# A change to a kernel

A Trainium2 kernel in raw Bass. Each change is traced through the code before it is run; then its result is given, and at the end why.

## The inputs

From the reference program:

~~~python
D_MODEL = 1024
BATCH = 1
SEQ = 256
DEPTH = 2
CHUNK = 64
N_A_LAYERS = DEPTH // 2
N_B_LAYERS = DEPTH - N_A_LAYERS
HEAD_DIM = 64
SB_HEADS = D_MODEL // HEAD_DIM
SB_BLOCK = 128
SW_Q_HEADS = D_MODEL // HEAD_DIM
SW_KV_HEADS = max(1, SW_Q_HEADS // 8)
SW_WINDOW = 128
SW_WINDOW_CHUNKS = SW_WINDOW // CHUNK
ROPE_THETA = 10000.0
N_GROUPS = 4
EXPERTS_PER_GROUP = 8
TOP_K_IN_GROUP = 2
EXPERT_FF = D_MODEL // 2
RMS_EPS = 1e-6
NEG_INF = -1e30
kernel_name = "yoco_stickbreak_swa_sink_hmoe"
_drawn_inputs = setup_inputs
def setup_inputs(seed: int = 0) -> dict:
    key = jax.random.key(seed)
    ks = jax.random.split(key, 20)
    f32 = jnp.float32
    D, NA, NB, L = D_MODEL, N_A_LAYERS, N_B_LAYERS, DEPTH
    G, Eg, F = N_GROUPS, EXPERTS_PER_GROUP, EXPERT_FF
    def nrm(k, shape, scale):
        return jax.random.normal(k, shape, f32) * scale
    def gain(k, shape):
        return 1.0 + 0.02 * jax.random.normal(k, shape, f32)
    sb_w = SB_HEADS * HEAD_DIM
    q_w = SW_Q_HEADS * HEAD_DIM
    kv_w = 2 * SW_KV_HEADS * HEAD_DIM
    return {
        "x": jax.random.normal(ks[0], (BATCH, SEQ, D), f32),
        "a_norm": gain(ks[1], (NA, D)),
        "a_w_qkv": nrm(ks[2], (NA, D, 3 * sb_w), D ** -0.5),
        "a_w_o": nrm(ks[3], (NA, sb_w, D), sb_w ** -0.5),
        "kv_norm": gain(ks[4], (D,)),
        "kv_w": nrm(ks[5], (D, kv_w), D ** -0.5),
        "b_norm": gain(ks[6], (NB, D)),
        "b_w_q": nrm(ks[7], (NB, D, q_w), D ** -0.5),
        "b_sinks": nrm(ks[8], (NB, SW_Q_HEADS), 0.5),
        "b_w_o": nrm(ks[9], (NB, q_w, D), q_w ** -0.5),
        "ffn_norm": gain(ks[10], (L, D)),
        "moe_w_group": nrm(ks[11], (L, D, G), D ** -0.5),
        "moe_b_group": nrm(ks[12], (L, G), 0.01),
        "moe_w_router": nrm(ks[13], (L, D, G, Eg), D ** -0.5),
        "moe_b_router": nrm(ks[14], (L, G, Eg), 0.01),
        "moe_w_gate": nrm(ks[15], (L, G, Eg, D, F), D ** -0.5),
        "moe_w_up": nrm(ks[16], (L, G, Eg, D, F), D ** -0.5),
        "moe_w_down": nrm(ks[17], (L, G, Eg, F, D), F ** -0.5),
        "final_norm": gain(ks[18], (D,)),
    }
def setup_inputs(seed=0):
    import zlib
    import numpy as np
    out = dict(_drawn_inputs(seed))
    spreads = {}
    factors = {'kv_norm': 3.284,
     'b_norm': 7.267,
     'b_sinks': 8.0,
     'moe_b_router': 3.561,
     'final_norm': 2.909}
    for name, (base, spread) in spreads.items():
        noise = np.random.default_rng([zlib.crc32(name.encode()), seed]).standard_normal(out[name].shape)
        drawn = base * np.exp(spread * noise) if base else spread * noise
        out[name] = __import__('jax').numpy.asarray(drawn.astype(out[name].dtype))
    for name, factor in factors.items():
        out[name] = (out[name] * factor).astype(out[name].dtype)
    return out
~~~

## The kernel

This version passes the check below. Parts that the changes do not touch are left out, as marked.

~~~python
from contextlib import ExitStack
import numpy as np
import concourse.bass as bass
from concourse import mybir
F32 = mybir.dt.float32
BF16 = mybir.dt.bfloat16
I32 = mybir.dt.int32
U32 = mybir.dt.uint32
ALU = mybir.AluOpType
ACT = mybir.ActivationFunctionType
AX = mybir.AxisListType
P = 128
SEQ, D = 256, 1024
T = SEQ // P
KD = D // P
DH = 64
# ... lines 17 to 21 left out
NG, NE = 4, 8
# ... lines 23 to 26 left out
CAP = 32
QUAD = P // CAP
RING = 12
SLOT = 4096
SLOTS_GROUP = 3 * NE
N_A, N_B = 8, 5
WARM_START = 6
WARM_LAST = (3, 3, 3)
# ... lines 35 to 39 left out
A_ID = 0
# ... lines 41 to 53 left out
SCR_A, SCR_B = 8, 4
# ... lines 55 to 75 left out
    first = np.zeros((P, SLOT), np.float32)
# ... lines 77 to 82 left out
    both = np.stack([in_slots(gate, slice(None)), in_slots(up, slice(None))], 3)
    both = both.reshape(NG, NE, P, 2, 2, KD // 2, FF).transpose(0, 1, 4, 2, 3, 5, 6)
    last = in_slots(down, slice(None)).reshape(NG, NE, 1, P, SLOT)
    both = both.reshape(NG, NE, 2, P, SLOT)
    return np.concatenate([both, last], 2).reshape(NG * SLOTS_GROUP, P, SLOT)
def small_parameters(a_norm, ffn_norm, kv_norm, b_norm, w_group, w_router, b_group, b_router, sinks):
# ... lines 89 to 92 left out
    for l in range(2):
        r = np.zeros((P, KD, NLOG), np.float32)
        r[:, :, 0:NG] = in_slots(w_group[l], slice(None))
        r[:, :, NPAD:] = in_slots(np.asarray(w_router[l]).reshape(D, EXP), slice(None))
        a[:, A_ROUTER + KD * NLOG * l:A_ROUTER + KD * NLOG * (l + 1)] = r.reshape(P, KD * NLOG)
        b = a[:, A_BIAS + NLOG * l:A_BIAS + NLOG * (l + 1)]
        b[:, NG:NPAD] = -3.0e38
        b[:, 0:NG] = b_group[l]
# ... lines 101 to 104 left out
def shape_constants(a):
# ... lines 106 to 109 left out
    half = DH // 2
    inv = np.float32(10000.0) ** (-np.arange(half, dtype=np.float32) / np.float32(half))
# ... lines 112 to 116 left out
    a[:, A_IOTA:A_IOTA + CAP] = np.arange(CAP)
    a[:, A_THR:A_THR + N_THR] = CAP * (1 + np.arange(N_THR))
def build(nc, x, small_in, w_a, w_moe0, w_b, w_moe1, final_norm, out):
    w_moe = (w_moe0, w_moe1)
    ctx = ExitStack()
    with ctx:
        def sb(name, shape, dt=F32):
            return ctx.enter_context(nc.sbuf_tensor(name, shape, dt))
        def sem(name):
            return ctx.enter_context(nc.semaphore(name))
        ring = sb("ring", [P, RING, SLOT])
        h = sb("h", [P, T, D])
        xT = sb("xT", [P, KD, SEQ])
        oT = sb("oT", [P, KD, SEQ])
        par = sb("par", [P, N_FIXED])
        sil = sb("sil", [P, 2, P])
        hT = sb("hT", [P, 2, P])
        counting = sb("counting", [P, 2, P], BF16)
        member = sb("member", [P, T, EXP], BF16)
# ... lines 136 to 142 stand in the diff
        ps = ctx.enter_context(nc.psum_tensor("ps", [P, 8, 512], F32))
        ident = par[:, A_ID:A_ID + P]
        gain = par[:, A_GAIN:A_GAIN + N_GAIN * KD].rearrange("p (i k) -> p i k", i=N_GAIN)
        wr = par[:, A_ROUTER:A_BIAS].rearrange("p (l k n) -> p l k n", l=2, k=KD)
        rbias = par[:, A_BIAS:N_FIXED].rearrange("p (l n) -> p l n", l=2)
        iota = par[:, A_IOTA:A_IOTA + CAP]
        xTkv = oT
        xg = xT
        def cutter(flat, size):
            at = [0]
            def cut(n):
                at[0] += n
                assert at[0] <= size
                return flat[:, at[0] - n:at[0]]
            return cut
        cut = cutter(ring[:, SCR_A:SCR_A + 2, :].rearrange("p b n -> p (b n)"), 2 * SLOT)
        v_rows = cut(T * D).rearrange("p (t n) -> p t n", t=T)
        qT = cut(2 * SEQ).rearrange("p (b q) -> p b q", b=2)
        kT = cut(2 * SEQ).rearrange("p (b k) -> p b k", b=2)
        za = cut(4 * 3 * P).rearrange("p (b a n) -> p b a n", b=2, a=2)
        sp = za
        wA = cut(4 * 3 * P).rearrange("p (b a n) -> p b a n", b=2, a=2)
        tri = cut(N_TRI)
        ntri, nones, strict, capc = (tri[:, P * i:P * (i + 1)] for i in range(4))
        maskc = strict
        cut = cutter(ring[:, SCR_B:SCR_B + 2, :].rearrange("p b n -> p (b n)"), 2 * SLOT)
        q_rows = cut(T * D).rearrange("p (t n) -> p t n", t=T)
        kdup = cut(KVH * SEQ).rearrange("p (h k) -> p h k", h=KVH)
        vwin = cut(3 * P).rearrange("p (w n) -> p w n", w=3)
        pB = cut(2 * PAIRS * P).rearrange("p (b m k) -> p b m k", b=2, m=PAIRS)
        qbd = cut(PAIRS * 2 * P).rearrange("p (m c a q) -> p m c a q", m=PAIRS, c=2, a=2)
        angles_sinks = cut(N_ROPE)
        sinks = angles_sinks[:, C_SINK:N_ROPE]
        mxB, nmxB, sumB, esB = (cut(2 * PAIRS).rearrange("p (b m) -> p b m", b=2) for _ in range(4))
        kr = pB[:, 0, 0:4, :].rearrange("p m k -> p (m k)").rearrange("p (r n) -> p r n", r=2)
        k2 = oT[:, 0:2, :].rearrange("p t n -> p (t n)").rearrange(
            "p (t h a d) -> p t h a d", t=T, h=KVH, a=2)
        ropes = oT[:, 2:6, :].rearrange("p t n -> p (t n)").rearrange("p (b n) -> p b n", b=2)
        pT = xT[:, :, :].rearrange("p k n -> p (k n)").rearrange(
# ... lines 182 to 191 stand in the diff
        esel = tiny(T * 8).rearrange("p (t n) -> p t n", t=T)
        goh = tiny(T * NG).rearrange("p (t n) -> p t n", t=T)
        gexp = tiny(T * NG).rearrange("p (t n) -> p t n", t=T)
        gsum = tiny(T)
        oh = tiny(2 * T * NE).rearrange("p (r t n) -> p r t n", r=2, t=T)
        prod = tiny(T * EXP).rearrange("p (t g e) -> p t g e", t=T, g=NG)
        e2 = tiny(T)
        w12 = tiny(2 * T).rearrange("p (r t) -> p r t", r=2)
        wsum = tiny(T * NE).rearrange("p (t n) -> p t n", t=T)
        msum = tiny(T * NE).rearrange("p (t n) -> p t n", t=T)
# ... lines 202 to 208 stand in the diff
        landed = [sem(f"landed{i}") for i in range(RING)]
        freed = sem("freed")
        x_in = [sem(f"x_in{t}") for t in range(T)]
        const_in = sem("const_in")
        params_in = sem("params_in")
        tri_in = sem("tri_in")
        rope_in = sem("rope_in")
        prepared = sem("prepared")
# ... lines 217 to 222 stand in the diff
        out_done = sem("out_done")
        xt_psum = sem("xt_psum")
        xt_act = sem("xt_act")
# ... lines 226 to 270 left out
        selt_psum = sem("selt_psum")
        selt_done = sem("selt_done")
# ... lines 273 to 276 left out
        silu_done = sem("silu_done")
        hact_done = sem("hact_done")
        ht_psum = sem("ht_psum")
# ... lines 280 to 287 stand in the diff
        block = ctx.enter_context(nc.Block())
        WO_BANKS = ((0, 1, 2, 3), (7, 2, 3, 7))
        PER = [[MOE_AT[l].count(b) for b in range(RING)] for l in range(2)]
# ... lines 291 to 294 left out
        def wait_a(eng, i):
            eng.wait_ge(landed[A_AT[i]], 16)
        def wait_b(eng, i, its):
            b = B_AT[i]
            eng.wait_ge(landed[b], its * (16 * PER[0][b]) + 16 * (IN_A[b] + 1))
        def wait_m(eng, layer, s, its, lit):
            b = MOE_AT[layer][s]
            here = 16 * (IN_A[b] + layer * IN_B[b] + MOE_AT[layer][0:s].count(b) + 1)
            if layer == 0:
# ... lines 304 to 309 stand in the diff
            elif n % 2:
# ... lines 311 to 318 stand in the diff
                    lit = g if r is None else eng.snap(r * NG + g)
                    group(g, eng.snap(lit + before), lit)
            if peel:
                group(0, before, 0)
                groups(1, None)
                eng.wait_ge(routed, layer + 1)
                n = eng.value_load(npass[0:1, layer:layer + 1], min_val=1, max_val=SEQ // CAP)
                with eng.If(n > 1):
                    with eng.Fori(1, n) as r:
                        groups(0, r)
                with eng.Else():
                    eng.nop()
                return n
            bound = eng.alloc_register(f"bound{layer}")
            eng.reg_mov(bound, 1)
            with nc.Fori(0, bound, engines=[eng.engine]) as r:
                groups(0, r)
                eng.wait_ge(routed, layer + 1)
                n = eng.value_load(npass[0:1, layer:layer + 1], min_val=1, max_val=SEQ // CAP)
                eng.reg_mov(bound, n)
            return n
        @block.sync
        def _(sp_):
            def load(b, src, its=0, used=0, n=SLOT):
                if isinstance(its, int):
                    if its * SLOTS_GROUP + used:
                        sp_.wait_ge(freed, its * SLOTS_GROUP + used)
                else:
                    sp_.wait_ge(freed, its * SLOTS_GROUP + used)
                sp_.dma_start(slot(b)[:, 0:n], src[:, 0:n]).then_inc(landed[b], 16)
# ... lines 349 to 351 left out
            half = SLOT // 2
            sp_.dma_start(slot(0)[:, 0:half], w_a[0, :, 0:half]).then_inc(first_in, 16)
            sp_.dma_start(slot(0)[:, half:SLOT], w_a[0, :, half:SLOT]).then_inc(landed[0], 16)
# ... lines 355 to 359 left out
            def load_group(layer, g, its, lit):
                for s in range(SLOTS_GROUP):
# ... lines 362 to 364 left out
                    src = w_moe[layer][bass.ds(g * SLOTS_GROUP + s, 1)].rearrange("a p n -> (a p) n")
                    load(MOE_AT[layer][s], src, its, used)
            def load_layer(layer, before):
                return passes(sp_, layer, before,
                              lambda g, its, lit: load_group(layer, g, its, lit), peel=True)
            n1 = load_layer(0, 0)
            its = sp_.snap(n1 * NG)
            for i in range(N_B):
                load(B_AT[i], w_b[i], its, MOE_AT[0].index(B_AT[i]) + 1, KD * 256 if i == 0 else SLOT)
                if i == 2:
                    sp_.wait_ge(freed, its * SLOTS_GROUP + MOE_AT[0].index(SCR_B + 1) + 1)
                    sp_.dma_start(angles_sinks, small_in[:, A_ROPE:N_SMALL]).then_inc(rope_in, 16)
            n2 = load_layer(1, its)
            sp_.wait_ge(freed, sp_.snap((n1 + n2) * NG) * SLOTS_GROUP + N_B + 1 + 1)
            sp_.dma_start(fgain, bc(final_norm.rearrange("(a n) -> a n", a=1), 0, P)
                          ).then_inc(fgain_in, 16)
            for i in range(2 * T):
                t, r = i // 2, slice(D // 2 * (i % 2), D // 2 * (i % 2 + 1))
# ... lines 383 to 386 left out
        def _(pool):
# ... lines 388 to 390 left out
            nc.gpsimd.memset(qT[:, :, :], 0.0).then_inc(zeroed, 1)
            pool.wait_ge(zeroed, 1)
            def norm(n):
# ... lines 394 to 399 stand in the diff
                    nc.gpsimd.tensor_tensor(ss[:, 2, one], ss[:, 1, one], expo[:, :],
                                            ALU.pow).then_inc(rstd_done, 1)
            def free(done, count):
                pool.wait_ge(done, count)
                pool.sem_inc(freed, 1)
            def free_experts(layer, before):
                pool.wait_ge(counted, layer + 1)
                nc.gpsimd.tensor_copy(npass[:, layer:layer + 1], cnt[:, 1:2]).then_inc(routed, 1)
                def free_group(g, it, lit):
                    for e in range(NE):
                        for done in (gu_half, gu_psum, y_psum):
                            free(done, it * NE + (e + 1))
# ... lines 412 to 418 left out
            for l, gi in enumerate((1, 4)):
                nc.gpsimd.tensor_tensor(wr[:, l, :, :], wr[:, l, :, :],
                                        bc(gain[:, gi, :].unsqueeze(2), 2, NLOG), ALU.mult)
            pool.wait_ge(tri_in, 16)
            nc.gpsimd.tensor_copy(counting[:, 0, :], strict)
            nc.gpsimd.tensor_scalar(counting[:, 1, :], nones, -1.0, None, ALU.mult).then_inc(prepared, 1)
# ... lines 425 to 430 left out
            n1 = free_experts(0, 0)
# ... lines 432 to 434 left out
            for i in range(4):
                t, half = i // 2, i % 2
                pool.wait_ge(rope_dve, i + 1)
                r = q_rows[:, t, 512 * half:512 * (half + 1)]
                nc.gpsimd.tensor_tensor(r, r, ropes[:, half, :], ALU.add).then_inc(rope_done, 1)
# ... lines 440 to 447 left out
            norm(3)
            free_experts(1, pool.snap(n1 * NG))
            norm(4)
# ... lines 451 to 467 stand in the diff
                act.wait_ge(xt_psum, T * n + t + 1)
                for gi, dst in gains:
                    src = ps[:, 2 * t, :].rearrange("p (k q) -> p k q", k=4)
                    if gi is None:
                        last = nc.scalar.activation(dst[:, 0:4, P * t:P * (t + 1)], src, ACT.Copy)
                        continue
                    for k in range(4):
                        last = nc.scalar.activation(dst[:, k, P * t:P * (t + 1)], src[:, k, :], ACT.Copy,
                                                    scale=gain[:, gi, k:k + 1])
                last.then_inc(xt_act, 1)
            nc.scalar.memzero(idx8[:, 0, 0, 0:1]).then_inc(y_act, 1)
            for t in range(T):
                square(0, t)
# ... lines 481 to 484 left out
            def qk_store(m):
# ... lines 486 to 489 left out
                nc.scalar.activation(qT[:, b, :], ps[:, b, 0:SEQ], ACT.Copy, scale=SCALE)
                nc.scalar.activation(kT[:, b, :], ps[:, b, SEQ:2 * SEQ], ACT.Copy).then_inc(qk_done, 1)
# ... lines 492 to 513 left out
            def moe(layer, before):
                gi = 1 + 3 * layer
                for t in range(T):
                    square(1 + 2 * layer, t)
                    store_transposed(1 + 2 * layer, t, [(None, xT)])
                act.wait_ge(gsub_done, 2 * layer + 1)
                nc.scalar.activation(gexp[:, :, :], gexp[:, :, :], ACT.Exp).then_inc(gexp_done, 1)
                act.wait_ge(gsub_done, 2 * layer + 2)
                nc.scalar.activation(e2, e2, ACT.Exp).then_inc(gexp_done, 1)
                def group(g, it, lit):
                    for k in range(KD):
                        act.wait_ge(xg_psum, it * KD + (k + 1))
                        nc.scalar.activation(xg[:, k, :], ps[:, B_XG[k % 2], 0:NE * CAP], ACT.Copy,
# ... lines 527 to 535 stand in the diff
                                             ).then_inc(silu_done, 1)
# ... lines 537 to 554 stand in the diff
                square(2, t)
            act.wait_ge(zeroed, 2)
            def store_q(i):
                act.wait_ge(qt_psum, i + 1)
                t, m0 = i // 2, 4 * (i % 2)
                nc.scalar.activation(qbd[0:DH, m0:m0 + 4, :, 0, :],
                                     ps[0:DH, i, :].rearrange("p (m c q) -> p m c q", m=4, c=2),
                                     ACT.Copy, scale=SCALE).then_inc(qt_act, 1)
            def exp_scores(c):
# ... lines 564 to 570 left out
                for m in range(PAIRS):
                    nc.scalar.activation(pB[:, b, m, 0:w],
                                         ps[:, 2 - 2 * b + m // 4, P * (m % 4):P * (m % 4) + w], ACT.Exp,
                                         bias=nmxB[:, b, m:m + 1], accum_out=sumB[:, b, m:m + 1])
                nc.scalar.activation(esB[:, b, :], esB[:, b, :], ACT.Exp).then_inc(p_exp, 1)
            def store_pT(c):
# ... lines 577 to 579 left out
                for i in range(2):
                    last = nc.scalar.activation(
                        pT[:, c % 2, 4 * i:4 * i + 4, :].rearrange("p m n -> p (m n)"),
                        ps[:, 4 + i, :], ACT.Copy)
# ... lines 584 to 591 left out
            store_q(3)
            exp_scores(2)
            exp_scores(3)
# ... lines 595 to 602 stand in the diff
            def link(ins):
                chain[0] += 1
                ins.then_inc(vchain, 1)
# ... lines 606 to 609 left out
                return chain[0]
            V = nc.vector
            def store_transposed(n, gains):
                for t in range(T):
                    dve.wait_ge(xt_psum, T * n + t + 1)
                    for gi, dst in gains:
                        src = ps[:, 2 * t + 1, :].rearrange("p (k q) -> p k q", k=4)
                        d = dst[:, 4:8, P * t:P * (t + 1)]
                        if gi is None:
                            last = V.tensor_copy(d, src)
# ... lines 620 to 626 stand in the diff
                                ).then_inc(xn_done, 1)
            dve.wait_ge(const_in, 16)
            store_transposed(0, [(0, xT)])
            for i in range(4):
                t, half = i % 2, i // 2
                dve.wait_ge(v_psum, i + 1)
                V.tensor_copy(v_rows[:, t, 512 * half:512 * (half + 1)], ps[:, 4 + i, :]).then_inc(v_done, 1)
# ... lines 634 to 637 left out
            for i in range(PAIRS + 3):
# ... lines 639 to 651 left out
                if 0 <= i - 1 < PAIRS:
# ... lines 653 to 656 left out
                    link(V.scalar_tensor_tensor(out=sp[:, b, :, :], in0=zb[:, :, 0:384], scalar=0.0,
                                                in1=za[:, b, :, :], op0=ALU.max, op1=ALU.add))
                    for a in range(2):
                        dg = sp[:, b, a, :].rearrange("p (k n) -> p k n", k=3)[:, 0::2, :]
                        last = V.tensor_tensor(dg, dg, both(maskc), ALU.mult)
# ... lines 662 to 666 left out
            def add_attention(layer, i):
                r = slice(512 * (i % 2), 512 * (i % 2 + 1))
                dve.wait_ge(wo_psum, 4 * layer + i + 1)
                V.tensor_tensor(h[:, i // 2, r], h[:, i // 2, r], ps[:, WO_BANKS[layer][i], :], ALU.add
# ... lines 671 to 675 left out
            def route(layer):
# ... lines 677 to 707 left out
                summed = mark(V.tensor_reduce(gsum, gexp[:, :, :], AX.X, ALU.add))
# ... lines 709 to 714 left out
                dve.wait_ge(vchain, summed)
# ... lines 716 to 732 left out
                for r in range(2):
                    last = V.tensor_tensor(oh[:, r, :, :], oh[:, r, :, :],
                                           spread(w12[:, r, :].unsqueeze(2), NE), ALU.mult)
# ... lines 736 to 738 left out
                mark(V.tensor_tensor(rank[:, :, :], rank[:, :, :],
                                     ps[:, 5, 0:T * EXP].rearrange("p (t n) -> p t n", t=T), ALU.add))
                dve.wait_ge(vchain, weighted)
                weights = mark(V.tensor_tensor(wsum[:, :, :], oh[:, 0, :, :], oh[:, 1, :, :], ALU.add))
                fullest = mark(V.reduce_max(cnt[:, 0:1], ps[:, 5, T * EXP:(T + 1) * EXP], AX.X))
# ... lines 744 to 746 left out
                V.tensor_scalar(thr[:, 0:N_THR], par[:, A_THR:A_THR + N_THR], cnt[:, 0:1], 1.0,
                                ALU.is_lt, ALU.add, accum_out=cnt[:, 1:2]).then_inc(counted, 1)
                dve.wait_ge(vchain, placed)
            def moe(layer, before):
                store_transposed(1 + 2 * layer, [(None, xT)])
                route(layer)
                def group(g, it, lit):
                    cols = bass.ds(g * NE, NE)
                    def by_expert(rows):
                        return rows.rearrange("p (e s) -> p e s", e=NE)
                    def chosen_rows():
                        for t in range(T):
                            last = V.tensor_tensor(by_expert(selg[:, t, :]), bc(iota.unsqueeze(1), 1, NE),
                                                   bc(rank[:, t, cols].unsqueeze(2), 2, CAP), ALU.is_equal)
                        return last
                    chosen_rows().then_inc(sel_done, 1)
                    dve.wait_ge(sel_done, it * 2 + 1)
                    for t in range(T):
                        last = V.tensor_scalar(selg[:, t, :], selg[:, t, :], ss[:, 2, t:t + 1], None,
                                               ALU.mult)
                    last.then_inc(selg_done, 1)
                    dve.wait_ge(xg_psum, it * KD + KD)
                    chosen_rows().then_inc(sel_done, 1)
                    dve.wait_ge(sel_done, it * 2 + 2)
                    for t in range(T):
                        last = V.tensor_tensor(by_expert(selg[:, t, :]), by_expert(selg[:, t, :]),
                                               bc(tokw[:, t, cols].unsqueeze(2), 2, CAP), ALU.mult)
                    last.then_inc(selw_done, 1)
                    V.tensor_scalar(rank[:, :, cols], rank[:, :, cols], float(-CAP), None, ALU.add)
                    for e in range(NE):
                        b = e % 2
# ... lines 778 to 795 stand in the diff
                for o, i, c0, c in ((dst, src, C_COS, slice(0, DH)),
                                    (tmp[:, :, 0:hd], src[:, :, hd:DH], C_SIN, slice(0, hd)),
                                    (tmp[:, :, hd:DH], src[:, :, 0:hd], C_SIN, slice(hd, DH))):
                    angles = angles_sinks[:, c0 + DH * t + c.start:c0 + DH * t + c.stop]
                    last = V.scalar_tensor_tensor(out=o, in0=i, scalar=ss[:, 2, t:t + 1],
                                                  in1=bc(angles.unsqueeze(1), 1, nh),
                                                  op0=ALU.mult, op1=ALU.mult)
                return last
            def rope_q(i):
# ... lines 805 to 807 left out
                t, half = i // 2, i % 2
                rope(*(a.rearrange("p (h d) -> p h d", h=8)
                       for a in (q_rows[:, t, 512 * half:512 * (half + 1)], ps[:, 6 + half, :],
                                 ropes[:, half, :])), t, 8).then_inc(rope_dve, 1)
            def store_q(i):
                dve.wait_ge(qt_psum, i + 1)
                t, m0 = i // 2, 4 * (i % 2)
                V.tensor_scalar(qbd[DH:P, m0:m0 + 4, :, 1, :],
                                ps[DH:P, i, :].rearrange("p (m c q) -> p m c q", m=4, c=2),
                                SCALE, None, ALU.mult).then_inc(qt_dve, 1)
# ... lines 818 to 821 left out
            def find_max(c):
# ... lines 823 to 827 left out
                V.tensor_scalar(nmxB[:, b, :], mxB[:, b, :], -1.0, None, ALU.mult)
                V.tensor_tensor(esB[:, b, :], sinks[:, :], mxB[:, b, :], ALU.subtract
                                ).then_inc(max_done, 1)
            def normalise(c):
# ... lines 832 to 834 left out
                link(V.tensor_tensor(sumB[:, b, :], sumB[:, b, :], esB[:, b, :], ALU.add))
                link(V.reciprocal(sumB[:, b, :], sumB[:, b, :]))
                V.tensor_tensor(pB[:, b, :, 0:w], pB[:, b, :, 0:w],
                                bc(sumB[:, b, :].unsqueeze(2), 2, w), ALU.mult).then_inc(p_done, 1)
# ... lines 839 to 846 left out
            for t in range(T):
# ... lines 848 to 850 left out
                for a in range(2):
                    last = V.tensor_tensor(k2[:, t, :, a, :], ka, kb, ALU.add)
            for r, win, r_in, t in ((slice(0, P), 0, slice(0, P), 0), (slice(0, P), 2, slice(0, P), 1),
                                    (slice(0, DH), 1, slice(DH, P), 0), (slice(DH, P), 1, slice(0, DH), 1)):
                last = V.tensor_scalar(vwin[r, win, :], kvt[r_in, t, P:2 * P], ss[r_in, 2, t:t + 1], None,
                                       ALU.mult)
# ... lines 857 to 878 left out
            normalise(3)
            add_attention(1, 0)
            store_o(2)
# ... lines 882 to 895 stand in the diff
            MM = nc.tensor.matmul
            def warm(bank, count):
                for _ in range(count):
                    MM(ps[:, bank, 2 * P:4 * P], ident, par[:, 0:2 * P], start=True, stop=True)
            def transpose_rows(n):
                src = v_rows if n == 0 else h
                for t in range(T):
                    if n == 0:
                        pe.wait_ge(xn_done, t + 1)
                    else:
                        rows_stand(pe, n, t)
                    for k in range(KD):
                        last = nc.tensor.transpose(ps[:, 2 * t + k // 4, P * (k % 4):P * (k % 4 + 1)],
                                                   src[:, t, P * k:P * (k + 1)], ident)
                    last.then_inc(xt_psum, 1)
            def xt_stands(n, t):
                pe.wait_ge(xt_act, T * n + t + 1)
                pe.wait_ge(xt_dve, T * n + t + 1)
            pe.wait_ge(zeroed, 1)
            for _ in range(WARM_START):
                MM(ps[:, 7, 0:SEQ], qT[:, 0, 0:P], qT[:, 0, :], start=True, stop=True)
            pe.wait_ge(const_in, 16)
            transpose_rows(0)
            def project_v(t, half, k0=0, k1=KD):
                wv = slot(A_AT[half]).rearrange("p (k n) -> p k n", k=KD)
                for k in range(k0, k1):
                    last = MM(ps[:, 4 + 2 * half + t, :], xT[:, k, P * t:P * (t + 1)], wv[:, k, :],
# ... lines 923 to 935 left out
            def project_out(layer, i, its=None, m0=0, m1=KD):
                t, half = i // 2, i % 2
                if m0 == 0 and layer == 0:
                    wait_a(pe, 6 + half)
                elif m0 == 0:
                    wait_b(pe, 3 + half, its)
                w = slot(B_AT[3 + half] if layer else A_AT[6 + half]).rearrange("p (m n) -> p m n", m=KD)
                for m in range(m0, m1):
                    last = MM(ps[:, WO_BANKS[layer][i], :], oT[:, m, P * t:P * (t + 1)], w[:, m, :],
# ... lines 945 to 947 left out
            for i in range(PAIRS + 3):
# ... lines 949 to 966 left out
                if 0 <= i - 1 < PAIRS:
# ... lines 968 to 975 left out
                    for z, r in heads:
                        MM(z[:, 0:SEQ], kT[r, b, 0:P], qT[r, b, :], start=True, stop=False,
                           skip_group_check=True)
# ... lines 979 to 986 left out
                if 0 <= i - 2 < PAIRS:
# ... lines 988 to 992 left out
                    for a in range(2):
                        z = ps[:, 2 + 2 * b + a, :]
                        s0 = sp[:, b, a, :]
                        MM(z[:, SEQ:SEQ + P], ntri, s0[:, SEQ:SEQ + P], start=False, stop=False,
                           skip_group_check=True)
                        MM(z[:, 0:SEQ], ntri, s0[:, 0:SEQ], start=False, stop=False, skip_group_check=True)
                        last = MM(z[:, P:SEQ], nones, s0[:, SEQ:SEQ + P], start=False, stop=True,
                                  skip_group_check=True)
                    last.then_inc(tail_psum, 1)
                if 0 <= i - 3 < PAIRS:
# ... lines 1003 to 1008 left out
                    for kt in range(2):
                        for a in range(2):
                            hd = 2 * m + a
                            last = MM(ps[DH * a:DH * (a + 1), 6 + b, P * kt:SEQ],
                                      v_rows[:, kt, DH * hd:DH * (hd + 1)],
                                      wA[:, b, a, SEQ * kt:SEQ if kt == 0 else SEQ + P],
                                      start=kt == 0, stop=kt == 1, skip_group_check=True)
# ... lines 1016 to 1027 left out
            def moe(layer, before):
                transpose_rows(1 + 2 * layer)
                pe.wait_ge(prepared, 1)
                for t in range(T):
                    xt_stands(1 + 2 * layer, t)
                    for k in range(KD):
                        last = MM(ps[:, 4, 64 * t:64 * t + NLOG], xT[:, k, P * t:P * (t + 1)],
# ... lines 1035 to 1042 stand in the diff
                for t in range(T + 1):
                    for u in range(min(t + 1, T)):
                        last = MM(ps[:, 5, EXP * t:EXP * (t + 1)], counting[:, 0 if u == t else 1, :],
# ... lines 1046 to 1060 stand in the diff
                        for k in ks:
                            if k >= 2:
                                pe.wait_ge(xg_done, it * KD + (k - 1))
                            for t in range(T):
                                last = MM(ps[:, B_XG[k % 2], 0:NE * CAP], h[:, t, P * k:P * (k + 1)],
                                          selg[:, t, :], start=t == 0, stop=t == T - 1)
                            last.then_inc(xg_psum, 1)
                    def gate_up(e, half):
                        s = 3 * e + half
                        wait_m(pe, layer, s, before, lit)
                        w = slot(MOE_AT[layer][s]).rearrange("p (u k f) -> p u k f", u=2, k=4)
                        for k in range(4):
                            for j in range(4):
                                kk = 4 * half + k
                                last = MM(ps[CAP * j:CAP * (j + 1), B_GU, 0:2 * P].rearrange(
                                              "p (u f) -> p u f", u=2),
                                          xg[:, kk, CAP * e:CAP * (e + 1)],
                                          w[:, :, k, P * j:P * (j + 1)],
                                          start=kk == 0, stop=kk == KD - 1, skip_group_check=True)
                        last.then_inc(gu_psum if half else gu_half, 1)
                    def keep_warm(e, i):
                        if e == NE - 1:
                            warm(B_SEL, WARM_LAST[i])
                    gather(range(KD // 2))
# ... lines 1085 to 1114 stand in the diff
                        for j in range(4):
                            for c in range(4):
                                last = MM(ps[CAP * c:CAP * (c + 1), B_Y, 0:256],
                                          hT[:, b, CAP * j:CAP * (j + 1)],
# ... lines 1119 to 1125 stand in the diff
            transpose_rows(2)
            def project_q(i, k0=0, k1=KD):
                t, half = i // 2, i % 2
                if k0 == 0:
                    wait_b(pe, 1 + half, its)
                if k0 == 0 and i >= 2:
                    pe.wait_ge(rope_dve, i - 1)
                w = slot(B_AT[1 + half]).rearrange("p (k n) -> p k n", k=KD)
                for k in range(k0, k1):
                    last = MM(ps[:, 6 + i % 2, :], xT[:, k, P * t:P * (t + 1)], w[:, k, :],
# ... lines 1136 to 1138 left out
            def transpose_q(t):
# ... lines 1140 to 1142 left out
                for half in range(2):
                    for m in range(4):
                        mm = 4 * half + m
                        last = nc.tensor.transpose(ps[:, 2 * t + half, P * m:P * (m + 1)],
                                                   q_rows[:, t, P * mm:P * (mm + 1)], ident)
                    last.then_inc(qt_psum, 1)
            def scores(c):
# ... lines 1150 to 1156 left out
                for m in range(PAIRS):
                    last = MM(ps[:, b + m // 4, P * (m % 4):P * (m % 4 + 1)],
# ... lines 1159 to 1161 left out
            def transpose_p(c):
# ... lines 1163 to 1167 left out
                for m in range(PAIRS):
                    last = nc.tensor.transpose(ps[:, 4 + m // 4, P * (m % 4):P * (m % 4 + 1)],
                                               pB[:, c % 2, m, :], ident)
# ... lines 1171 to 1186 left out
            wait_b(pe, 0, its)
# ... lines 1188 to 1257 left out
~~~

## The check

Each version is built for the chip and then run in the instruction-level simulator with its race detector on. The run must end, and the outputs must be finite and agree with the reference within bounds. A version can fail by a data race, a semaphore race, a deadlock, NaN or inf, wrong values, a read of memory that it has not written, or a refusal by the build. The simulator fills memory that was never written with NaN and refuses most reads of bytes that still belong to an earlier tile.

## Change 1, to the kernel above

~~~diff
--- before.py
+++ after.py
@@ -136,7 +136,7 @@
         idx8 = sb("idx8", [P, 2, T, 8], U32)
         tokw = sb("tokw", [P, T, EXP])
         rank = sb("rank", [P, T, EXP])
-        ss = sb("ss", [P, 3, T])
+        ss = sb("ss", [P, 4, T])
         npass = sb("npass", [P, 2], I32)
         cnt = sb("cnt", [P, 2])
         expo = sb("expo", [P, 1])
@@ -182,10 +182,10 @@
             "p (b m n) -> p b m n", b=2, m=PAIRS)
         flat_o = oT[:, :, :].rearrange("p k n -> p (k n)")
         cut = cutter(flat_o, KD * SEQ)
-        yq = cut(D)
         selg = cut(T * NE * CAP).rearrange("p (t n) -> p t n", t=T)
-        selT = cut(2 * T * P).rearrange("p (q t n) -> p q t n", q=2, t=T)
-        tiny = cutter(flat_o, D)
+        selT = cut(2 * T * P).rearrange("p (x t n) -> p x t n", x=2, t=T)
+        yq = cut(D // 4)
+        tiny = cutter(flat_o[:, D:2 * D], D)
         logit = tiny(T * NLOG).rearrange("p (t n) -> p t n", t=T)
         gtop8 = tiny(T * 8).rearrange("p (t n) -> p t n", t=T)
         etop8 = tiny(T * 8).rearrange("p (t n) -> p t n", t=T)
@@ -202,7 +202,7 @@
         thr = tiny(8)
         fgain = ring[:, MOE_AT[1][12], 0:D]
         flat_x = xT[:, :, :].rearrange("p k n -> p (k n)").rearrange("p (t n) -> p t n", t=T)
-        acc = ps[:, 0:4, :].rearrange("p (t h) n -> p t h n", t=T)
+        acc = ps[:, 0:4, :].rearrange("p c (t n) -> p t c n", t=T)
         B_GU, B_Y, B_HT, B_SEL = 4, 5, 6, 7
         B_XG = (B_SEL, B_Y)
         first_in = sem("first_in")
@@ -217,6 +217,8 @@
         fgain_in = sem("fgain_in")
         zeroed = sem("zeroed")
         squared = sem("squared")
+        squared_dve = sem("squared_dve")
+        halves_added = sem("halves_added")
         var_done = sem("var_done")
         rstd_done = sem("rstd_done")
         xn_done = sem("xn_done")
@@ -280,8 +282,7 @@
         ht_done = sem("ht_done")
         y_psum = sem("y_psum")
         y_act = sem("y_act")
-        y_dve = sem("y_dve")
-        summed = [sem(f"summed{t}") for t in range(T)]
+        summed = sem("summed")
         added = [sem(f"added{t}") for t in range(T)]
         counted = sem("counted")
         stored = sem("stored")
@@ -304,6 +305,8 @@
                 eng.wait_ge(landed[b], lit * (16 * PER[0][b]) + here)
             else:
                 eng.wait_ge(landed[b], its * (16 * PER[0][b]) + lit * (16 * PER[1][b]) + here)
+        def quarters(rows, t, half):
+            return rows[:, t, D // 2 * half:D // 2 * (half + 1)].rearrange("p (c n) -> p c n", c=2)
         def rows_stand(eng, n, t):
             if n == 0:
                 eng.wait_ge(x_in[t], 16)
@@ -311,8 +314,8 @@
                 eng.wait_ge(h_done, 4 * (n // 2) + 2 * (t + 1))
             else:
                 eng.wait_ge(added[t], 2)
-        def sums_stand(eng, t, its):
-            eng.wait_ge(summed[t], its * 4)
+        def sums_stand(eng, its):
+            eng.wait_ge(summed, its * NE)
         def passes(eng, layer, before, group, peel=False):
             def groups(first, r):
                 with nc.Fori(first, NG, engines=[eng.engine], hint_back_edge=True) as g:
@@ -394,6 +397,11 @@
                 for t in range(T):
                     pool.wait_ge(squared, T * n + t + 1)
                     one = slice(t, t + 1)
+                    if n == 4:
+                        pool.wait_ge(squared_dve, t + 1)
+                        nc.gpsimd.tensor_tensor(ss[:, 0, one], ss[:, 0, one], ss[:, 3, one], ALU.add
+                                                ).then_inc(halves_added, 1)
+                        pool.wait_ge(halves_added, t + 1)
                     nc.gpsimd.tensor_scalar(ss[:, 1, one], ss[:, 0, one], 1.0 / D, EPS, ALU.mult, ALU.add
                                             ).then_inc(var_done, 1)
                     pool.wait_ge(var_done, T * n + t + 1)
@@ -451,17 +459,12 @@
         @block.scalar
         def _(act):
             after_attention = ps[:, 5:7, :].rearrange("p b n -> p (b n)")
-            def square(n, t, its=None):
+            def square(n, t):
                 rows = h[:, t, :]
-                if n == 4:
-                    sums_stand(act, t, its)
-                    rows = acc[:, t, :, :].rearrange("p h n -> p (h n)")
-                else:
-                    rows_stand(act, n, t)
+                rows_stand(act, n, t)
                 if n in (1, 3) and t:
                     act.wait_ge(squared, T * n + t)
-                unread = (v_rows[:, t, :], after_attention, q_rows[:, t, :], after_attention,
-                          flat_x[:, t, :])[n]
+                unread = (v_rows[:, t, :], after_attention, q_rows[:, t, :], after_attention)[n]
                 nc.scalar.activation(unread, rows, ACT.Square,
                                      accum_out=ss[:, 0, t:t + 1]).then_inc(squared, 1)
             def store_transposed(n, t, gains):
@@ -527,9 +530,9 @@
                                              scale=gain[:, gi, k:k + 1]).then_inc(xg_done, 1)
                     for e in range(NE):
                         b = e % 2
-                        if e == 1:
-                            act.wait_ge(selt_psum, it + 1)
-                            nc.scalar.activation(selT.rearrange("p q t n -> p (q t n)"), ps[:, B_SEL, :],
+                        if e % 2:
+                            act.wait_ge(selt_psum, it * (NE // 2) + (e // 2 + 1))
+                            nc.scalar.activation(selT.rearrange("p x t n -> p (x t n)"), ps[:, B_SEL, :],
                                                  ACT.Copy).then_inc(selt_done, 1)
                         act.wait_ge(gu_psum, it * NE + (e + 1))
                         nc.scalar.activation(sil[:, b, :], ps[:, B_GU, 0:P], ACT.Silu
@@ -537,18 +540,13 @@
                         act.wait_ge(ht_psum, it * NE + (e + 1))
                         nc.scalar.activation(hT[:, b, :], ps[:, B_HT, 0:P], ACT.Copy).then_inc(ht_done, 1)
                         act.wait_ge(y_psum, it * NE + (e + 1))
-                        r0 = CAP * (e % QUAD)
-                        for c in (2, 3):
-                            last = nc.scalar.activation(
-                                yq[r0:r0 + CAP, 256 * c:256 * (c + 1)],
-                                ps[CAP * c:CAP * (c + 1), B_Y, 0:256], ACT.Copy)
-                        last.then_inc(y_act, 1)
+                        nc.scalar.activation(yq, ps[:, B_Y, 0:D // 4], ACT.Copy).then_inc(y_act, 1)
                 return passes(act, layer, before, group)
             n1 = moe(0, 0)
             its = act.snap(n1 * NG)
             for t in range(T):
-                sums_stand(act, t, its)
-                nc.scalar.activation(h[:, t, 0:D // 2], acc[:, t, 0, :], ACT.Copy).then_inc(added[t], 1)
+                sums_stand(act, its)
+                nc.scalar.activation(quarters(h, t, 0), acc[:, t, 0:2, :], ACT.Copy).then_inc(added[t], 1)
             for t in range(T):
                 store_transposed(2, t, [(2, xTkv), (3, xT)])
             for t in range(T):
@@ -595,8 +593,10 @@
             store_pT(2)
             store_pT(3)
             n2 = moe(1, its)
-            for t in range(T):
-                square(4, t, act.snap((n1 + n2) * NG))
+            sums_stand(act, act.snap((n1 + n2) * NG))
+            for t in range(T):
+                nc.scalar.activation(quarters(flat_x, t, 0), acc[:, t, 0:2, :], ACT.Square,
+                                     accum_out=ss[:, 0, t:t + 1]).then_inc(squared, 1)
         @block.vector
         def _(dve):
             chain = [0]
@@ -620,7 +620,7 @@
                         else:
                             last = V.tensor_tensor(d, src, bc(gain[:, gi, 4:8].unsqueeze(2), 2, P), ALU.mult)
                     last.then_inc(xt_dve, 1)
-            V.memset(cnt[:, :], 0.0).then_inc(y_dve, 1)
+            V.memset(cnt[:, :], 0.0)
             for t in range(T):
                 dve.wait_ge(rstd_done, t + 1)
                 V.tensor_scalar(v_rows[:, t, :], h[:, t, :], ss[:, 2, t:t + 1], None, ALU.mult
@@ -778,18 +778,12 @@
                         dve.wait_ge(silu_done, it * NE + (e + 1))
                         V.tensor_tensor(sil[:, b, :], sil[:, b, :], ps[:, B_GU, P:2 * P], ALU.mult
                                         ).then_inc(hact_done, 1)
-                        dve.wait_ge(y_psum, it * NE + (e + 1))
-                        r0 = CAP * (e % QUAD)
-                        for c in (0, 1):
-                            last = V.tensor_copy(yq[r0:r0 + CAP, 256 * c:256 * (c + 1)],
-                                                 ps[CAP * c:CAP * (c + 1), B_Y, 0:256])
-                        last.then_inc(y_dve, 1)
                 return passes(dve, layer, before, group)
             n1 = moe(0, 0)
             its = dve.snap(n1 * NG)
             for t in range(T):
-                sums_stand(dve, t, its)
-                V.tensor_copy(h[:, t, D // 2:D], acc[:, t, 1, :]).then_inc(added[t], 1)
+                sums_stand(dve, its)
+                V.tensor_copy(quarters(h, t, 1), acc[:, t, 2:4, :]).then_inc(added[t], 1)
             store_transposed(2, [(2, xTkv), (3, xT)])
             def rope(dst, src, tmp, t, nh):
                 hd = DH // 2
@@ -882,14 +876,21 @@
             store_o(3)
             for i in range(1, 4):
                 add_attention(1, i)
-            moe(1, its)
+            n2 = moe(1, its)
+            sums_stand(dve, dve.snap((n1 + n2) * NG))
+            for t in range(T):
+                V.scalar_tensor_tensor(out=quarters(flat_x, t, 1), in0=acc[:, t, 2:4, :], scalar=1.0,
+                                       in1=acc[:, t, 2:4, :], op0=ALU.mult, op1=ALU.mult,
+                                       accum_out=ss[:, 3, t:t + 1]).then_inc(squared_dve, 1)
             dve.wait_ge(fgain_in, 16)
             for t in range(T):
                 dve.wait_ge(rstd_done, T * 4 + t + 1)
                 for half in range(2):
-                    r = slice(D // 2 * half, D // 2 * (half + 1))
-                    V.scalar_tensor_tensor(out=h[:, t, r], in0=acc[:, t, half, :], scalar=ss[:, 2, t:t + 1],
-                                           in1=fgain[:, r], op0=ALU.mult, op1=ALU.mult
+                    if t == 0 and half == 0:
+                        dve.wait_ge(squared, T * 4 + T)
+                    gains = fgain[:, D // 2 * half:D // 2 * (half + 1)].rearrange("p (c n) -> p c n", c=2)
+                    V.scalar_tensor_tensor(out=quarters(h, t, half), in0=acc[:, t, 2 * half:2 * half + 2, :],
+                                           scalar=ss[:, 2, t:t + 1], in1=gains, op0=ALU.mult, op1=ALU.mult
                                            ).then_inc(out_done, 1)
         @block.tensor
         def _(pe):
@@ -1035,8 +1036,8 @@
                                   wr[:, layer, k, :], start=k == 0, stop=k == KD - 1)
                 last.then_inc(lg_psum, 1)
                 def start_sums(t):
-                    for half in range(2):
-                        MM(acc[:, t, half, :], ident, h[:, t, D // 2 * half:D // 2 * (half + 1)], start=True,
+                    for c in range(4):
+                        MM(acc[:, t, c, :], ident, h[:, t, D // 4 * c:D // 4 * (c + 1)], start=t == 0,
                            stop=False, skip_group_check=True)
                 start_sums(0)
                 pe.wait_ge(member_done, layer + 1)
@@ -1046,15 +1047,15 @@
                                   member[:, u, :], start=u == 0, stop=u == min(t, T - 1))
                 last.then_inc(rank_psum, 1)
                 start_sums(1)
-                def combine(it, q):
-                    pe.wait_ge(y_act, it * NE + (QUAD * (q + 1) + 1))
-                    pe.wait_ge(y_dve, it * NE + (QUAD * (q + 1) + 1))
-                    if q == 0:
-                        pe.wait_ge(selt_done, it + 1)
-                    for i in range(4):
-                        t, half = i // 2, i % 2
-                        MM(acc[:, t, half, :], selT[:, q, t, :], yq[:, 512 * half:512 * (half + 1)],
-                           start=False, stop=False, skip_group_check=True).then_inc(summed[t], 1)
+                def combine(it, e):
+                    pe.wait_ge(selt_done, it * (NE // 2) + (e // 2 + 1))
+                    pe.wait_ge(y_act, it * NE + (e + 2))
+                    for t in range(T):
+                        for c in range(4):
+                            r = slice(CAP * c, CAP * (c + 1))
+                            last = MM(acc[:, t, c, :], selT[r, e % 2, t, :], yq[r, :], start=False,
+                                      stop=False, skip_group_check=True)
+                    last.then_inc(summed, 1)
                 def group(g, it, lit):
                     pe.wait_ge(selg_done, it + 1)
                     def gather(ks):
@@ -1085,30 +1086,32 @@
                     pe.wait_ge(xg_done, it * KD + KD // 2)
                     gate_up(0, 0)
                     gather(range(KD // 2, KD))
-                    def transpose_shares():
+                    def transpose_shares(e0):
                         pe.wait_ge(selw_done, it + 1)
-                        for q in range(2):
+                        for x in range(2):
                             for t in range(T):
-                                last = nc.tensor.transpose(ps[:, B_SEL, P * (2 * q + t):P * (2 * q + t + 1)],
-                                                           selg[:, t, P * q:P * (q + 1)], ident)
+                                at = P * (T * x + t)
+                                for c in range(4):
+                                    last = MM(ps[CAP * c:CAP * (c + 1), B_SEL, at:at + P],
+                                              selg[:, t, CAP * (e0 + x):CAP * (e0 + x + 1)], ident,
+                                              start=True, stop=True, skip_group_check=True)
                         last.then_inc(selt_psum, 1)
                     pe.wait_ge(xg_done, it * KD + KD)
                     for e in range(NE):
                         b = e % 2
-                        if e == 1:
-                            transpose_shares()
+                        if e % 2:
+                            transpose_shares(e - 1)
                         if e:
                             keep_warm(e, 0)
                             gate_up(e, 0)
                             keep_warm(e, 1)
                         gate_up(e, 1)
-                        if e == QUAD:
-                            combine(it, 0)
+                        if e:
+                            combine(it, e - 1)
                         pe.wait_ge(hact_done, it * NE + (e + 1))
                         nc.tensor.transpose(ps[:, B_HT, 0:P], sil[:, b, :], ident).then_inc(ht_psum, 1)
                         pe.wait_ge(ht_done, it * NE + (e + 1))
                         pe.wait_ge(y_act, it * NE + (e + 1))
-                        pe.wait_ge(y_dve, it * NE + (e + 1))
                         keep_warm(e, 2)
                         wait_m(pe, layer, 3 * e + 2, before, lit)
                         w = slot(MOE_AT[layer][3 * e + 2]).rearrange("p (j n) -> p j n", j=4)
@@ -1119,7 +1122,7 @@
                                           w[:, j, 256 * c:256 * (c + 1)],
                                           start=j == 0, stop=j == 3, skip_group_check=True)
                         last.then_inc(y_psum, 1)
-                    combine(it, 1)
+                    combine(it, NE - 1)
                 return passes(pe, layer, before, group)
             n1 = moe(0, 0)
             its = pe.snap(n1 * NG)
~~~

### Trace

1. The diff, hunk by hunk.
 - `ss` grows from 3 to 4 columns per token block.
 - `oT` is re-cut: `selg` 0:512, `selT` 512:1024, `yq` 1024:1280, `tiny` over 1024:2048.
 - `acc` puts column quarter c in bank c, with token block t at columns 256t.
 - New semaphores are `squared_dve`, `halves_added` and a single `summed`; `y_dve` goes away.
 - `quarters` is added, and `sums_stand` loses its t.
 - Pool `norm(4)` adds `ss[:, 3]` into `ss[:, 0]`.
 - ACT `square` loses n == 4. The `selT` copy runs at each odd e, and one `yq` copy covers all partitions.
 - ACT and DVE split the final squares by halves, and DVE loses its share of the y copy.
 - PE: `start_sums` goes by quarter, `combine` runs per expert on 32-row tiles, and `transpose_shares` runs per expert pair into bank 7.

2. Space and aliasing. `ss` grows by 8 bytes per partition, and the cuts of `oT` total 1280 of 2048. Does `yq` (1024:1280) destroy live `tiny` data? `yq` is first written after `y_psum`, hence after `selg_done`, which DVE raises after `route`. The printed group lines read `rank`, `tokw`, `ss`, `iota` and `selg`, none of which is in `tiny`. This closes on `pe.wait_ge(selg_done, it + 1)`.

3. `start_sums`. For t = 0, four matmuls with start=True clear the bits of banks 0 to 3 and write columns 0:256. For t = 1, start=False finds clear bits in 256:512 and overwrites, as the Trainium skill's PSUM page states for bits cleared by a first matmul. Do banks 2 and 3 still hold unread transposes of block 1? The logits loop calls `xt_stands` for both t before `start_sums(0)`, so both readers have finished. This closes.

4. `combine`. For quarter c, `selT[32c:32c+32, e % 2, t, :]` is [32, 128], `yq[32c:32c+32, :]` is [32, 256] and the output is [128, 256] in bank c. Both inputs start at partition 32c. Could two row tiles meet in one bank? Row tile c always writes bank c, so the warning about different row tiles does not apply among these. The mathematics matches: `yq` row 32c+s holds columns 256c onward of slot s, and `selT` repeats the 32 slots in each quadrant.

5. `yq` and bank 5. The `memzero` gives `y_act` 1. Expert e's copy makes it it*8+e+2, which `combine(it, e)` awaits. The overwrite of `yq` for e+1 waits on `y_psum`, whose matmuls follow `combine(it, e)` on PE; matmuls complete in program order. The next write of bank 5 waits `y_act` at it*8+e+2, or, for the next group's gather, follows `combine(it, 7)`. These close.

6. `selT` reuse. At e = 1 the shares of experts 0 and 1 go to bank 7, and ACT raises `selt_done` to it*4+1. Combines 0 (at e = 1) and 1 (at e = 2) read it. At e = 3 `transpose_shares(2)` follows combine 1 on PE, so ACT's new copy, behind `selt_psum` it*4+2, cannot overtake that read. Bank 7 itself was drained, since combine 0 waited `selt_done` it*4+1. The trip e = 5 repeats this. `selg` is rewritten for the next group only after DVE's `silu_done` for e = 7, which ACT raises after its last `selT` copy. These close.

7. Last trip, e = 7, and the other user of bank 7. `keep_warm` is unchanged: `if e == NE - 1: warm(B_SEL, WARM_LAST[i])`. B_SEL is 7 and `WARM_LAST = (3, 3, 3)`. `warm` writes `ps[:, bank, 2 * P:4 * P]`, columns 256:512, with start=True. PE's order at e = 7 is `transpose_shares(6)`, `keep_warm(7, 0)`, `gate_up(7, 0)`, `keep_warm(7, 1)`, `gate_up(7, 1)`, `combine(it, 6)`. Does anything make PE wait for ACT's copy before the first warm?
 - `transpose_shares(6)` writes expert 7's shares (x = 1) at 256 and 384, exactly the columns that `warm` overwrites.
 - Its increment releases ACT's `act.wait_ge(selt_psum, it * (NE // 2) + (e // 2 + 1))`, it*4+4, and ACT then reads all 512 columns of bank 7.
 - PE's next wait on `selt_done` it*4+4 is inside `combine(it, 6)`, after six warm matmuls. Before them stands no wait at all for `keep_warm(7, 0)`, and only `wait_m` on a landed DMA before `keep_warm(7, 1)`.
 So the PE write and the ACT read of the same bank and bytes are unordered. Before the change the transposes ran only at e = 1, and `combine(it, 0)` at e = 4 waited `selt_done` before the warms at e = 7, so the order was present and is now lost. `keep_warm(7, 2)` follows `combine(it, 6)` and is ordered. The fault occurs in the first group. The PSUM page also makes a simultaneous access of this kind a bank collision, and if the warm lands first, expert 7 gets identity data for its shares.

8. The final squares. DVE's new instruction has `in0=acc[:, t, 2:4, :]` and `in1=acc[:, t, 2:4, :]`, both in PSUM. The PSUM page allows a VectorE instruction one PSUM tensor input; a second reads as zeros without an error. Would the build refuse it? The Trainium skill names no refusal for this form, so the point stays open as either a refusal or a wrong sum of squares. By contrast, line 657 reads `zb` with `za` from SBUF, so it gives no precedent for two PSUM inputs.

9. Final semaphores. `summed` rises once per expert, 8 per group, and `sums_stand` waits its*8. Pool waits `squared` 9 and 10 and `squared_dve` 1 and 2 before the sum, then `halves_added`. ACT squares banks 0 and 1 while DVE squares banks 2 and 3, and DVE enters bank 0 only after `squared` reaches 10. `y_dve` has lost its producers and its waits together. These close.

10. Weighing. The race of step 7 is present in every group, layer 0's first included, whatever the timing, because no semaphore joins the two accesses. The two-PSUM-input instruction of step 8 acts only at the end if it builds; a refusal at build is the main rival. Forecast: a data race in bank 7 between PE's warm matmuls and ACT's copy into `selT` at the last expert.

Verdict before the run: it fails with a data race (chance of passing: 3 in 100).

### Result

The version was refused by the build.

~~~text
AssertionError: scalar_tensor_tensor: in0 and in1 cannot both be in PSUM; an instruction reads at most one non-scalar input from PSUM (copy one to SBUF first)
  line 1258, in kernel: build(nc, *args)
  line 600, in build: @block.vector
  line 882, in _: V.scalar_tensor_tensor(out=quarters(flat_x, t, 1), in0=acc[:, t, 2:4, :], scalar=1.0,
~~~

## Trying a fix

Step 8 found the refusal: `in0` and `in1` are both `acc[:, t, 2:4, :]` at line 882. One input needs an ordered SBUF copy. Step 7's bank 7 race needs a wait too, as does `transpose_rows(2)`, whose block 0 overwrites banks 0 to 3 before block 1 is copied.

~~~diff
--- before.py
+++ after.py
@@ -880,6 +880,8 @@
             sums_stand(dve, dve.snap((n1 + n2) * NG))
             for t in range(T):
+                copied = mark(V.tensor_copy(quarters(flat_x, t, 1), acc[:, t, 2:4, :]))
+                dve.wait_ge(vchain, copied)
                 V.scalar_tensor_tensor(out=quarters(flat_x, t, 1), in0=acc[:, t, 2:4, :], scalar=1.0,
-                                       in1=acc[:, t, 2:4, :], op0=ALU.mult, op1=ALU.mult,
+                                       in1=quarters(flat_x, t, 1), op0=ALU.mult, op1=ALU.mult,
                                        accum_out=ss[:, 3, t:t + 1]).then_inc(squared_dve, 1)
             dve.wait_ge(fgain_in, 16)
@@ -1082,4 +1084,5 @@
                     def keep_warm(e, i):
                         if e == NE - 1:
+                            pe.wait_ge(selt_done, it * (NE // 2) + NE // 2)
                             warm(B_SEL, WARM_LAST[i])
                     gather(range(KD // 2))
@@ -1127,4 +1130,5 @@
             n1 = moe(0, 0)
             its = pe.snap(n1 * NG)
+            pe.wait_ge(added[1], 2)
             transpose_rows(2)
             def project_q(i, k0=0, k1=KD):
~~~

Line 882 then reads PSUM once, behind a completed copy into `flat_x`, which no matmul still needs. ACT's fourth `selT` copy precedes the warms, and both halves of block 1 leave `acc` before PE transposes block 0 into banks 0 and 1. The waits look only at earlier PE work, so no cycle arises. `mark` likely stands beside `link` in left-out lines; its scope and hidden conflicts remain the risk. Chance of passing: 79 in 100.

The patched version passed the check.

The passing run confirms the repair of line 882; it tests no wait alone, and the patched version was not run on a chip. The patch cures all three. "overwrites banks 0 to 3" is false: block 0 writes banks 0 and 1. The scope of `mark` was a guess. `added[1]` at 2 also waits for DVE's copy of block 1, which reads banks 2 and 3 and needs no order against block 0's transposes. ACT could square the upper half instead.

## Why change 1 failed

The deciding rule is that a VectorE instruction takes at most one tensor input from PSUM. The builder's assertion states it, and the PSUM page of the Trainium skill gives the same limit. The builder checks it as it traces the call, so no semaphore or timing matters.

Before the change, the final squares were ACT's alone: `ACT.Square` over the whole row of `acc`, a single PSUM input. DVE's gain instruction already took its second tensor, `fgain`, from SBUF.

On a chip. The build refuses this version, so no program exists and nothing reaches a chip.

The trace in hindsight. Step 8 found the very instruction and the one-input limit, then left the point open "as either a refusal or a wrong sum of squares". Step 10 then forecast a data race and ranked the instruction second, as something that "acts only at the end if it builds". That order is wrong: the build traces every instruction before the simulator can meet a race in the first group.

Step 7's race was never seen in a run, since the failing version did not build and the patched version already holds a wait against it. The printed waits support it: nothing on PE waits for `selt_done` between `transpose_shares(6)` and `keep_warm(7, 0)`. One detail of step 7 is too broad: the warm writes `par[:, 0:2 * P]`, so only block 0's shares, at columns 256:384, would get the identity, and block 1's, at 384:512, would get the parameters that follow it in `par`.

The trace also missed a second race that the new `acc` layout makes. `transpose_rows(2)` starts block 0 once `added[0]` is 2 and writes all 512 columns of banks 0 and 1, while ACT may still be reading block 1's sums, `acc[:, 1, 0:2, :]`, from columns 256:512 of those banks. Before the change block 1's sums lay in banks 2 and 3. No run showed this race either; the patched version orders it with the wait on `added[1]`.

To carry over. When a change gives a VectorE instruction two tensor inputs, check where both live: two PSUM tensor inputs, even the same one twice, break the one-PSUM-input limit, and this builder refuses them before any race can show.
